# Residual block merging gated convolution, spatial gating and forget-gated causal attention

A Trainium2 kernel in Tile, and a series of changes to it. Each change is traced through the code, then its result is given.

The kernel normalises and transposes `x` into `h_hi` and `h_lo`, then forms each projection as three matmul terms of high and low parts, most of them in column slabs that `slab` loads and splits. Slab work sits in `queue` as generators, and `fill(n)` places n of their steps between the steps of spatial mixing, attention and the convolution's normalisation; `later` delays each `stat` by a few steps. In attention, `score` builds a normalised probability tile, `turned` transposes it, `weigh` accumulates it against V, and `ready` prepares the operands of a later head. The merges then collect three gated branches in `part`, `whole` splits the sum into `m_hi` and `m_lo`, and `out_tiles` multiplies by `w_out` and adds `x`. PE order is fixed by `tc.manual_schedule`; on the other engines, outside the opening block that fixes the Scalar, Vector and GpSimd order too, the framework orders work by priority, data dependencies and slots, which a tile takes at its first write and gives up after its last access.

## The inputs

The reference program's inputs, by name, type and shape:

~~~text
x: float32 [1, 1024, 1024]
norm_g: float32 [1, 1024]
w_in: float32 [1, 1024, 8200]
b_gate: float32 [1, 3072]
conv_w: float32 [1, 31, 512]
conv_b: float32 [1, 512]
conv_norm_g: float32 [1, 512]
conv_norm_b: float32 [1, 512]
w_a: float32 [1, 512, 1024]
gmlp_norm_g: float32 [1, 512]
w_s: float32 [1, 4, 128, 128]
b_s: float32 [1, 4, 128]
w_b: float32 [1, 512, 1024]
q_norm_g: float32 [1, 64]
k_norm_g: float32 [1, 64]
b_f: float32 [1, 8]
w_c: float32 [1, 512, 1024]
w_out: float32 [1, 1024, 1024]
~~~

## The kernel

This version passes the check below.

~~~python
from contextlib import ExitStack
import concourse.bass as bass
import concourse.tile as tile
from concourse import mybir
from concourse.masks import make_identity
from concourse._compat import with_exitstack
F32 = mybir.dt.float32
F32R = mybir.dt.float32r
AF = mybir.ActivationFunctionType
ALU = mybir.AluOpType
PSUM = bass.MemoryType.PSUM
DRAM = bass.MemoryType.DRAM
P = 128
EPS = 1e-6
BIG = 3.0e38
NEG = -1.0e30
LINE = 128
PRIO = 4000
PLAN = (3, 2, 6, 5, 4, 3)
GAPS = (5, 5, 5, 5, 5, 5, 5, 5, 6, 10)
WARM = 15
NPRE = sum(PLAN)
TENSOR = {mybir.EngineType.PE}
START = {mybir.EngineType.PE, mybir.EngineType.Activation, mybir.EngineType.DVE, mybir.EngineType.Pool}
@with_exitstack
def trunk_kernel(ctx, tc, x, norm_g, w_in, b_gate, conv_w, conv_b, conv_norm_g, conv_norm_b,
                 w_a, gmlp_norm_g, w_s, b_s, w_b, q_norm_g, k_norm_g, b_f, w_c, w_out, out):
    nc = tc.nc
    S, D = x.shape[1], x.shape[2]
    DA = conv_b.shape[1]
    DB = gmlp_norm_g.shape[1]
    HD = q_norm_g.shape[1]
    NH = b_f.shape[1]
    DC = NH * HD
    KW = conv_w.shape[1]
    NG = w_s.shape[1]
    NT = S // P
    KC = D // P
    JA, JB, JC = DA // P, DB // P, DC // P
    HALF = 512
    NHALF = S // HALF
    G0 = 0
    A0 = 3 * D
    AZ0 = A0 + 2 * DA
    BU0 = AZ0 + DA
    BV0 = BU0 + DB
    BZ0 = BV0 + DB
    Q0 = BZ0 + DB
    K0 = Q0 + DC
    V0 = K0 + DC
    CZ0 = V0 + DC
    F0 = CZ0 + DC
    x2, w2, out2 = x[0], w_in[0], out[0]
    def f32(ap):
        return ap.bitcast(F32)
    def pool(name, bufs=1, **kw):
        c = ExitStack()
        return c, c.enter_context(tc.tile_pool(name=name, bufs=bufs, **kw))
    const = ctx.enter_context(tc.tile_pool(name="const", bufs=1))
    edge = ctx.enter_context(tc.tile_pool(name="edge", bufs=1, side="right"))
    wpool = ctx.enter_context(tc.tile_pool(name="wpool", bufs=3))
    dram = ctx.enter_context(tc.tile_pool(name="dram", bufs=1, space=DRAM))
    mm_ctx, mm = pool("mm", bufs=2, space=PSUM)
    st_ctx, stp = pool("stp", bufs=1, space=PSUM)
    h_ctx, hpool = pool("hpool")
    h_hi = hpool.tile([P, KC, S], F32R, name="h_hi")
    h_lo = hpool.tile([P, KC, S], F32R, name="h_lo")
    hT = [[t[:, kc] for kc in range(KC)] for t in (h_hi, h_lo)]
    mix_ctx, mixp = pool("mixp")
    mixT = mixp.tile([P, JB, S], F32, name="mixT")
    vo_ctx, vo = pool("vo", bufs=JC, side="right")
    vp = [vo.tile([P, NT, P], F32, name=f"v{p}", tag="vo") for p in range(JC)]
    prep_ctx, prep = pool("prep")
    cv_ctx, cv = pool("cv")
    with tc.high_priority(offset=8 * PRIO):
        nc.scalar.preload_act_table_set("natural_log_exp_and_others")
    ident = const.tile([P, P], F32, name="ident")
    make_identity(nc, ident)
    mask = const.tile([P, P], F32, name="mask")
    nc.gpsimd.memset(mask, 0.0)
    nc.gpsimd.affine_select(out=mask, in_=mask, pattern=[[-1, P]], compare_op=ALU.is_ge,
                            fill=NEG, base=0, channel_multiplier=1)
    ones_ln = const.tile([P, P], F32R, name="ones_ln")
    nc.vector.memset(f32(ones_ln), 1.0 / DA)
    ones_hd = const.tile([P, P], F32R, name="ones_hd")
    nc.vector.memset(f32(ones_hd), 0.0)
    for j in range(P // HD):
        nc.vector.memset(f32(ones_hd[j * HD:(j + 1) * HD, j * HD:(j + 1) * HD]), 1.0 / HD)
    eps = edge.tile([P, 24], F32, name="eps")[:, 0:1]
    nc.vector.memset(eps, EPS)
    NVEC = 42
    vec = const.tile([P, 2 * LINE // 4], F32, name="vec")[:, 0:NVEC]
    cwT = const.tile([P, JA, LINE // 4], F32, name="cwT")[:, :, 0:KW]
    def newton(out_, ms, y0, y2, a, eng=None):
        if eng is None:
            nc.scalar.activation(y2, y0, AF.Square)
        else:
            eng.tensor_tensor(y2, y0, y0, op=ALU.mult)
        nc.vector.scalar_tensor_tensor(a, ms, EPS, y2, op0=ALU.add, op1=ALU.mult)
        nc.vector.tensor_scalar(a, a, -0.5, 1.5, op0=ALU.mult, op1=ALU.add)
        if out_ is not None:
            nc.vector.tensor_tensor(out_, y0, a, op=ALU.mult)
    def rsqrt(out_, ms, y0, y2, a):
        nc.scalar.activation(y0, ms, AF.Ln, bias=eps)
        nc.scalar.activation(y0, y0, AF.Exp, scale=-0.5)
        newton(out_, ms, y0, y2, a)
    KH = 4
    lo_eng = [nc.gpsimd]
    def slab(src, kchunks, c0):
        out_ = []
        v = src.rearrange("(kc p) n -> p kc n", p=P)
        with tc.high_priority(offset=2 * PRIO):
            for k0 in range(0, kchunks, KH):
                raw = wpool.tile([P, KH, P], F32, name="raw", bufs=2)
                nc.sync.dma_start(out=raw, in_=v[:, k0:k0 + KH, c0:c0 + P])
                hi = wpool.tile([P, KH, P], F32R, name="w_hi")
                lo = wpool.tile([P, KH, P], F32R, name="w_lo")
                nc.scalar.copy(hi, raw)
                lo_eng[0].tensor_tensor(lo, raw, f32(hi), op=ALU.subtract)
                out_.append((hi, lo))
        return out_
    def gemm_steps(w, act, evac):
        for hf in range(NHALF):
            ps = mm.tile([P, HALF], F32, name="ps", tag="mm")
            ts = slice(hf * HALF, (hf + 1) * HALF)
            for kc in range(len(w) * KH):
                wk, k = w[kc // KH], kc % KH
                for n, (a, b) in enumerate(((0, 0), (0, 1), (1, 0))):
                    nc.tensor.matmul(ps, lhsT=wk[a][:, k, :], rhs=act[b][kc][:, ts],
                                     start=kc == 0 and n == 0, stop=kc == len(w) * KH - 1 and n == 2)
                if kc == len(w) * KH - 1:
                    evac(hf, ps, ts)
                yield
    def gemm_T(w, act, evac):
        for _ in gemm_steps(w, act, evac):
            pass
    queue, later = [], []
    def fill(n):
        while n > 0 and queue:
            if next(queue[0], 0) == 0:
                queue.pop(0)
                continue
            n -= 1
            for item in list(later):
                item[0] -= 1
                if item[0] == 0:
                    later.remove(item)
                    item[1]()
    def qk_steps(c0, gcol, res):
        w = slab(w2, KC, c0)
        qn = prep.tile([P, S], F32, name="qn", bufs=2)
        res.append(qn)
        def evac(hf, ps, ts):
            raw = qn[:, ts]
            sq = prep.tile([P, HALF], F32, name="sq")
            hi = prep.tile([P, HALF], F32R, name="sqhi")
            lo = prep.tile([P, HALF], F32R, name="sqlo")
            nc.scalar.copy(raw, ps)
            nc.scalar.activation(hi, ps, AF.Square)
            nc.scalar.activation(sq, ps, AF.Square)
            nc.vector.tensor_tensor(lo, sq, f32(hi), op=ALU.subtract)
            def stat():
                y0 = prep.tile([P, HALF], F32, name="y0")
                s2 = prep.tile([P, HALF], F32, name="s2")
                st = stp.tile([P, HALF], F32, name="st", tag="st")
                nc.tensor.matmul(st, lhsT=ones_hd, rhs=hi, start=True, stop=False)
                nc.tensor.matmul(st, lhsT=ones_hd, rhs=lo, start=False, stop=True)
                rsqrt(None, st, y0, s2, s2)
                nc.gpsimd.tensor_tensor(raw, raw, y0, op=ALU.mult)
                nc.vector.scalar_tensor_tensor(raw, raw, vec[:, gcol:gcol + 1], s2,
                                               op0=ALU.mult, op1=ALU.mult)
            later.append([7, stat])
        yield from gemm_steps(w, hT, evac)
    PADC = KW - 1
    glu_d = [dram.tile([P, S], F32, name=f"glu_d{j}") for j in range(JA)]
    acc_d = [dram.tile([P, S], F32, name=f"acc_d{j}") for j in range(JA)]
    accn_d = [dram.tile([P, S], F32, name=f"accn_d{j}") for j in range(JA)]
    glu_done = []
    def glu_steps(j):
        sig = []
        def gate_half(hf, ps, ts):
            sig.append(prep.tile([P, HALF], F32, name="gst", bufs=2))
            ins = nc.scalar.activation(sig[hf], ps, AF.Sigmoid)
            if j == JA - 1 and hf == NHALF - 1:
                with tc.issue_after(ins.ins):
                    nc.scalar.preload_act_table_set("natural_log_exp_and_others")
        def value_half(hf, ps, ts):
            ins = nc.vector.tensor_tensor(sig[hf], ps, sig[hf], op=ALU.mult)
            nc.sync.dma_start(out=glu_d[j][:, ts], in_=sig[hf])
            if hf == NHALF - 1:
                glu_done.append(j)
            if glu_done:
                pace(ins, 6 * (hf + 1))
        yield from gemm_steps(slab(w2, KC, A0 + DA + j * P), hT, gate_half)
        yield from gemm_steps(slab(w2, KC, A0 + j * P), hT, value_half)
    def conv():
        for j in range(JA):
            assert j in glu_done
            for hf in range(NHALF):
                a_in = cv.tile([P, PADC + HALF], F32, name="a_in", bufs=2)
                acc = cv.tile([P, HALF], F32, name="acc")
                if hf == 0:
                    nc.gpsimd.memset(a_in[:, 0:PADC], 0.0)
                    nc.sync.dma_start(out=a_in[:, PADC:PADC + HALF], in_=glu_d[j][:, 0:HALF])
                else:
                    nc.sync.dma_start(out=a_in, in_=glu_d[j][:, hf * HALF - PADC:(hf + 1) * HALF])
                for k in range(KW):
                    if k == 0:
                        nc.vector.tensor_scalar(acc, a_in[:, 0:HALF], cwT[:, j, 0:1], vec[:, j:j + 1],
                                                op0=ALU.mult, op1=ALU.add)
                    else:
                        nc.vector.scalar_tensor_tensor(acc, a_in[:, k:k + HALF], cwT[:, j, k:k + 1], acc,
                                                       op0=ALU.mult, op1=ALU.add)
                    if k == KW - 1:
                        nc.sync.dma_start(out=acc_d[j][:, hf * HALF:(hf + 1) * HALF], in_=acc)
                    yield
    taps = conv()
    LATE = 2 * PRIO
    def pace(ins, n):
        for _ in range(n):
            with tc.issue_after(ins.ins), tc.high_priority(offset=-LATE):
                if next(taps, 0) == 0:
                    return
    wnat = w2.rearrange("(kc p) n -> p kc n", p=P)
    cT_d = dram.tile([NH, S], F32, name="cT_d")
    GATES = [(bi, d) for bi in (2, 1, 0) for d in range(KC) if (bi, d) != (0, 0)]
    gpre = {g: dram.tile([P, S], F32, name=f"gpre{n}") for n, g in enumerate(GATES[:NPRE])}
    def gate_pre(n):
        bi, d = GATES[n]
        def evac(hf, ps, ts):
            st = prep.tile([P, HALF], F32, name="gst", bufs=2)
            nc.scalar.copy(st, ps)
            nc.sync.dma_start(out=gpre[bi, d][:, ts], in_=st)
        yield from gemm_steps(slab(w2, KC, G0 + bi * D + d * P), hT, evac)
    with ExitStack() as ph:
        p0 = ph.enter_context(tc.tile_pool(name="p0", bufs=1))
        p0x = ph.enter_context(tc.tile_pool(name="p0x", bufs=2))
        ps0 = ph.enter_context(tc.tile_pool(name="ps0", bufs=3, space=PSUM))
        NV = DC + NH
        NVP = DC + LINE // 4
        N1 = DC // 2
        gb = p0.tile([P, D], F32, name="gb", tag="gbw")
        bfb = p0.tile([P, LINE // 4], F32, name="bfb")[:, 0:NH]
        fz = p0.tile([P, NT, NH], F32, name="fz")
        def load_x(i):
            xts.append(p0x.tile([P, D], F32, name="xt", bufs=4))
            nc.sync.dma_start(out=xts[i], in_=x2[i * P:(i + 1) * P, :])
        class Weights:
            def __init__(self, c0, n, f0=None):
                self.hi, self.lo, self.raw = [], [], []
                self.n = n if f0 is None else NV
                most = mixT.rearrange("p j s -> p (j s)")[:, 0:(KC - 1) * NV].rearrange("p (k n) -> p k n", n=NV)
                last = p0x.tile([P, NVP], F32, name="wv", bufs=1)
                if f0 is not None:
                    nc.sync.dma_start(out=most[:, :, n:NV], in_=wnat[:, 0:KC - 1, f0:f0 + NH])
                    nc.sync.dma_start(out=last[:, n:NV], in_=wnat[:, KC - 1, f0:f0 + NH])
                for kc in range(KC):
                    wv = most[:, kc] if kc < KC - 1 else last
                    nc.sync.dma_start(out=wv[:, 0:n], in_=wnat[:, kc, c0:c0 + n])
                    self.raw.append(wv[:, 0:self.n])
            def split(self, kc, eng):
                hi = p0x.tile([P, NVP], F32R, name="wv_hi", bufs=KC)[:, 0:self.n]
                lo = p0x.tile([P, NVP], F32R, name="wv_lo", bufs=KC)[:, 0:self.n]
                nc.scalar.copy(hi, self.raw[kc])
                eng.tensor_tensor(lo, self.raw[kc], f32(hi), op=ALU.subtract)
                self.hi.append(hi)
                self.lo.append(lo)
        xts = []
        junk = prep.tile([P, D], F32, name="junk", tag="qn", bufs=2)
        def norm(i, r, pieces):
            xt = xts[i]
            nc.scalar.activation(junk, xt, AF.Square, scale=float(D) ** -0.5, accum_out=r[:, 4:5])
            yield
            nc.scalar.activation(r[:, 0:1], r[:, 4:5], AF.Ln, bias=eps)
            yield
            nc.scalar.activation(r[:, 0:1], r[:, 0:1], AF.Exp, scale=-0.5)
            yield
            newton(r[:, 3:4], r[:, 4:5], r[:, 0:1], r[:, 1:2], r[:, 2:3], nc.vector)
            for c in range(0, D, D // pieces):
                cs = slice(c, c + D // pieces)
                nc.vector.scalar_tensor_tensor(xt[:, cs], xt[:, cs], r[:, 3:4], gb[:, cs], op0=ALU.mult, op1=ALU.mult)
            yield
        def trans(i):
            for j in range(KC // 4):
                tp = ps0.tile([P, 4, P], F32, name="tp")
                for k in range(4):
                    kc = j * 4 + k
                    nc.tensor.transpose(tp[:, k, :], xts[i][:, kc * P:(kc + 1) * P], ident)
                dst = (slice(None), slice(4 * j, 4 * j + 4), slice(i * P, (i + 1) * P))
                nc.scalar.copy(h_hi[dst], tp)
                nc.vector.tensor_tensor(h_lo[dst], tp, f32(h_hi[dst]), op=ALU.subtract)
                yield
        def prod(i, w, lag=0):
            pa = ps0.tile([P, HALF], F32, name="pa", bufs=2)
            pb = mm.tile([P, HALF], F32, name="pb", tag="mm")
            ts = slice(i * P, (i + 1) * P)
            done = 0
            for kc in range(KC):
                todo = [(kc, h_hi, w.hi), (kc, h_lo, w.hi)]
                todo += [(k, h_hi, w.lo) for k in range(max(kc - lag, 0), KC if kc == KC - 1 else kc - lag + 1)]
                for k, a, b in todo:
                    st, sp = done == 0, done == 3 * KC - 1
                    done += 1
                    nc.tensor.matmul(pa[:, 0:N1], lhsT=a[:, k, ts], rhs=b[k][:, 0:N1], start=st, stop=sp)
                    nc.tensor.matmul(pb[:, 0:NV - N1], lhsT=a[:, k, ts], rhs=b[k][:, N1:NV], start=st, stop=sp)
                if kc < KC - 1:
                    yield
            for p in range(JC):
                src = (pa, pb)[p // 2][:, (p % 2) * P:(p % 2 + 1) * P]
                (nc.scalar.copy if p % 2 else nc.vector.tensor_copy)(vp[p][:, i, :], src)
            nc.vector.tensor_tensor(fz[:, i, :], pb[:, N1:N1 + NH], bfb, op=ALU.add)
            yield
        def steps(*gens):
            for g in gens:
                next(g)
        def stat():
            return p0x.tile([P, 5], F32, name="r", bufs=NT)
        with tc.high_priority(offset=8 * PRIO), tc.manual_schedule(engines=START):
            wz = prep.tile([P, HALF], F32R, name="wz", tag="sqlo")
            nc.vector.memset(f32(wz), 0.0)
            wu = stp.tile([P, HALF], F32, name="wu", tag="st")
            load_x(0)
            nc.sync.dma_start(out=gb, in_=norm_g[0:1, :].broadcast_to([P, D]))
            load_x(1)
            wv = Weights(V0, DC, F0)
            nc.sync.dma_start(out=bfb, in_=b_f[0:1, :].broadcast_to([P, NH]))
            load_x(2)
            load_x(3)
            for _ in range(WARM):
                nc.tensor.matmul(wu, lhsT=wz[:, 0:P], rhs=wz, start=True, stop=True)
            ns = [norm(i, stat(), 4 if i == 0 else 2) for i in range(NT)]
            ts_ = [trans(i) for i in range(NT)]
            ps_ = [prod(i, wv, 2 if i == 0 else 0) for i in range(NT)]
            steps(ns[0], ns[0], ns[0], ns[1], ns[0])
            wv.split(0, nc.vector)
            steps(ns[1], ts_[0], ns[1], ts_[0])
            wv.split(1, nc.gpsimd)
            steps(ps_[0], ps_[0], ns[1])
            wv.split(2, nc.gpsimd)
            wv.split(3, nc.vector)
            steps(ps_[0], ps_[0])
            wv.split(4, nc.gpsimd)
            wv.split(5, nc.vector)
            steps(ps_[0])
            wv.split(6, nc.gpsimd)
            wv.split(7, nc.vector)
            steps(ts_[1], ts_[1], ns[2], ns[2], ns[2])
            steps(ps_[0], ps_[1], ps_[0], ps_[1], ns[2], ps_[0], ps_[1], ps_[1], ps_[1], ts_[2], ts_[2], ps_[1])
            for i in range(2, NT):
                if i + 2 < NT:
                    load_x(i + 2)
                if i + 1 < NT:
                    steps(ns[i + 1], ns[i + 1], ns[i + 1])
                steps(ps_[i - 1], ps_[i - 1])
                steps(*[ps_[i]] * 3)
                if i + 1 < NT:
                    steps(ns[i + 1], ps_[i], ps_[i], ts_[i + 1], ts_[i + 1], ps_[i])
                else:
                    steps(*[ps_[i]] * 5)
        order = tc.manual_schedule(engines=TENSOR)
        order.__enter__()
        qk0 = []
        queue += [glu_steps(j) for j in range(JA)]
        fill(2 * KC)
        rows = p0.tile([NVEC, P], F32, name="rows")
        nc.vector.memset(rows, 0.0)
        nc.sync.dma_start(out=rows[0:4], in_=conv_b[0].rearrange("(j p) -> j p", p=P))
        nc.sync.dma_start(out=rows[4:8], in_=conv_norm_g[0].rearrange("(j p) -> j p", p=P))
        nc.sync.dma_start(out=rows[8:12], in_=conv_norm_b[0].rearrange("(j p) -> j p", p=P))
        nc.sync.dma_start(out=rows[12:36], in_=b_gate[0].rearrange("(j p) -> j p", p=P))
        for j in range(2):
            nc.sync.dma_start(out=rows[36:37, j * HD:(j + 1) * HD], in_=q_norm_g[0:1, :])
            nc.sync.dma_start(out=rows[37:38, j * HD:(j + 1) * HD], in_=k_norm_g[0:1, :])
        nc.sync.dma_start(out=rows[38:42], in_=gmlp_norm_g[0].rearrange("(j p) -> j p", p=P))
        cw = p0x.tile([KW, DA], F32, name="cw", tag="wv", bufs=1)
        nc.sync.dma_start(out=cw, in_=conv_w[0])
        pv_ = ps0.tile([P, 4, P], F32, name="pv_", tag="tp")
        nc.tensor.transpose(pv_[:, 0, 0:NVEC], rows, ident[0:NVEC, 0:NVEC])
        nc.vector.tensor_copy(vec, pv_[:, 0, 0:NVEC])
        pc_ = ps0.tile([P, 4, P], F32, name="pc_", tag="tp")
        for j in range(JA):
            nc.tensor.transpose(pc_[:, j, 0:KW], cw[:, j * P:(j + 1) * P], ident[0:KW, 0:KW])
        nc.vector.tensor_copy(cwT, pc_[:, 0:JA, 0:KW])
        lt = [p0.tile([P, NT, NH], F32, name=f"lt{n}") for n in range(4)]
        nc.vector.scalar_tensor_tensor(lt[0], fz, -1.0, fz, op0=ALU.mult, op1=ALU.max)
        nc.scalar.activation(lt[0], lt[0], AF.Exp, scale=-1.0)
        nc.vector.tensor_scalar(lt[1], lt[0], 2.0, None, op0=ALU.add)
        nc.vector.reciprocal(lt[1], lt[1])
        nc.vector.tensor_tensor(lt[1], lt[0], lt[1], op=ALU.mult)
        nc.vector.tensor_tensor(lt[2], lt[1], lt[1], op=ALU.mult)
        nc.vector.tensor_scalar(lt[3], lt[2], 1.0 / 17, None, op0=ALU.mult)
        for n in (15, 13, 11, 9, 7, 5, 3):
            nc.vector.scalar_tensor_tensor(lt[3], lt[3], 1.0 / n, lt[2], op0=ALU.add, op1=ALU.mult)
        nc.vector.scalar_tensor_tensor(lt[3], lt[3], 1.0, lt[1], op0=ALU.add, op1=ALU.mult)
        nc.vector.tensor_scalar(lt[0], fz, 0.0, None, op0=ALU.min)
        nc.vector.scalar_tensor_tensor(lt[3], lt[3], -2.0, lt[0], op0=ALU.mult, op1=ALU.add)
        lfT = p0x.tile([NH, S], F32, name="lfT", tag="xt", bufs=4)
        zer = p0x.tile([NH, S], F32, name="zer", tag="xt", bufs=4)
        nc.gpsimd.memset(zer, 0.0)
        fill(KC)
        for q in range(2):
            pf = ps0.tile([P, 4, P], F32, name="pf", tag="tp")
            for k in range(4):
                nc.tensor.transpose(pf[0:NH, k, :], lt[3][:, 4 * q + k, :], ident)
            nc.vector.tensor_copy(lfT[:, q * HALF:(q + 1) * HALF], pf[0:NH].rearrange("p a b -> p (a b)"))
        cT = p0x.tile([NH, S], F32, name="cT", tag="xt", bufs=4)
        nc.vector.tensor_tensor_scan(out=cT, data0=lfT, data1=zer, initial=0.0, op0=ALU.add, op1=ALU.add)
        nc.vector.tensor_scalar(cT, cT, -float(HD) ** 0.5, None, op0=ALU.mult)
        nc.sync.dma_start(out=cT_d, in_=cT)
        bsb = p0.tile([P, NG, P], F32, name="bsb")
        wsT = p0.tile([P, NG, 2, P], F32R, name="wsT", tag="gbw")
        nc.sync.dma_start(out=bsb.rearrange("p g t -> p (g t)"),
                          in_=b_s[0].rearrange("g t -> (g t)")[None, :].broadcast_to([P, NG * P]))
        ws = p0x.tile([P, NG, P], F32, name="ws", tag="xt", bufs=4)
        nc.sync.dma_start(out=ws, in_=w_s[0].rearrange("g t s -> t g s"))
        nc.gpsimd.affine_select(out=ws, in_=ws, pattern=[[0, NG], [-1, P]], compare_op=ALU.is_ge,
                                fill=0.0, base=0, channel_multiplier=1)
        fill(KC)
        tw = ps0.tile([P, NG, P], F32, name="tw", tag="tp")
        for g in range(NG):
            nc.tensor.transpose(tw[:, g, :], ws[:, g, :], ident)
        nc.scalar.copy(wsT[:, :, 0, :], tw)
        nc.vector.tensor_tensor(wsT[:, :, 1, :], tw, f32(wsT[:, :, 0, :]), op=ALU.subtract)
        fill(1000)
        gates = iter(range(NPRE))
        queue += [qk_steps(Q0, 36, qk0), qk_steps(K0, 37, qk0)] + [gate_pre(next(gates)) for _ in range(PLAN[0])]
        wb = Weights(BV0, DB)
        for kc in range(KC):
            wb.split(kc, nc.vector if kc % 3 else nc.gpsimd)
        def mixing(i):
            ts = slice(i * P, (i + 1) * P)
            tv = ps0.tile([P, HALF], F32, name="tv", tag="pa", bufs=2)
            for kc in range(KC):
                for n, (a, b) in enumerate(((h_hi, wb.hi), (h_hi, wb.lo), (h_lo, wb.hi))):
                    nc.tensor.matmul(tv, lhsT=a[:, kc, ts], rhs=b[kc][:, 0:DB],
                                     start=kc == 0 and n == 0, stop=kc == KC - 1 and n == 2)
            r = p0x.tile([P, 5], F32, name="gr")
            nc.scalar.activation(mixT[:, :, ts], tv.rearrange("p (g t) -> p g t", g=NG), AF.Square,
                                 scale=float(DB) ** -0.5, accum_out=r[:, 4:5])
            rsqrt(r[:, 3:4], r[:, 4:5], r[:, 0:1], r[:, 1:2], r[:, 2:3])
            vg = p0x.tile([P, 2, DB], F32R, name="vg", tag="xt", bufs=4)
            nc.scalar.activation(vg[:, 0], tv, AF.Copy, scale=r[:, 3:4])
            ins = nc.vector.scalar_tensor_tensor(vg[:, 1], tv, r[:, 3:4], f32(vg[:, 0]), op0=ALU.mult,
                                                 op1=ALU.subtract)
            pace(ins, 3)
            yield
            for g0 in range(0, NG, 2):
                pm = ps0.tile([P, 2, 2, P], F32, name="pm", tag="tp")
                for gg in range(2):
                    g = g0 + gg
                    for z in range(2):
                        nc.tensor.matmul(pm[:, gg].rearrange("p a t -> p (a t)"), lhsT=vg[:, z, g * P:(g + 1) * P],
                                         rhs=wsT[:, g].rearrange("p a t -> p (a t)"), start=z == 0, stop=z == 1)
                for gg in range(2):
                    g = g0 + gg
                    dst, gain = mixT[:, g, ts], vec[:, 38 + g:39 + g]
                    nc.vector.scalar_tensor_tensor(dst, pm[:, gg, 1], gain, bsb[:, g], op0=ALU.mult, op1=ALU.add)
                    ins = nc.vector.scalar_tensor_tensor(dst, pm[:, gg, 0], gain, dst, op0=ALU.mult, op1=ALU.add)
            pace(ins, 3)
            yield
        ms = [mixing(i) for i in range(NT)]
        for i in range(NT):
            next(ms[i])
            fill(KC - 2)
            if i:
                next(ms[i - 1])
            fill(2)
        fill(6)
        next(ms[NT - 1])
    with ExitStack() as ph:
        stk = ph.enter_context(tc.tile_pool(name="stk", bufs=2))
        pp = ph.enter_context(tc.tile_pool(name="pp", bufs=3))
        g1 = ph.enter_context(tc.tile_pool(name="g1", bufs=1))
        ps_s = ph.enter_context(tc.tile_pool(name="ps_s", bufs=2, space=PSUM))
        ps_t = ph.enter_context(tc.tile_pool(name="ps_t", bufs=2, space=PSUM))
        ps_v = ph.enter_context(tc.tile_pool(name="ps_v", bufs=1, space=PSUM))
        NPHI, NPLO = 2, 2
        phis = [g1.tile([P, 5, P], F32R, name=f"phi{n}") for n in range(NPHI)]
        plos = [g1.tile([P, 5, P], F32R, name=f"plo{n}") for n in range(NPLO)]
        for t in phis + plos:
            nc.gpsimd.memset(f32(t[:, 0, :]), 0.0)
        kls = [g1.tile([P, S], F32R, name=f"kl{e}") for e in range(2)]
        for e, t in enumerate(kls):
            nc.gpsimd.memset(f32(t[(1 - e) * HD:(2 - e) * HD]), 0.0)
        turn = [0, 0]
        def stack(e, qn, kn):
            own = slice(e * HD, (e + 1) * HD)
            oth = slice((1 - e) * HD, (2 - e) * HD)
            kl = kls[e]
            ka = stk.tile([P, S], F32R, name="ka")
            qa = stk.tile([P, S], F32R, name="qa")
            nc.scalar.copy(ka[own], kn[own])
            nc.scalar.copy(ka[oth], kn[own])
            nc.vector.tensor_copy(qa[own], qn[own])
            for hf in range(NHALF):
                ts = slice(hf * HALF, (hf + 1) * HALF)
                nc.gpsimd.tensor_tensor(qa[oth, ts], qn[own, ts], f32(qa[own, ts]), op=ALU.subtract)
            for hf in range(NHALF):
                ts = slice(hf * HALF, (hf + 1) * HALF)
                nc.gpsimd.tensor_tensor(kl[own, ts], kn[own, ts], f32(ka[own, ts]), op=ALU.subtract)
            return qa, ka, kl, own
        def head_v(h):
            vc = stk.tile([P, NT, 2 * HD], F32R, name="vc")
            vsrc = vp[h // 2][:, :, (h % 2) * HD:(h % 2 + 1) * HD]
            nc.scalar.copy(vc[:, :, 0:HD], vsrc)
            nc.gpsimd.tensor_tensor(vc[:, :, HD:2 * HD], vsrc, f32(vc[:, :, 0:HD]), op=ALU.subtract)
            return vc
        prs, cbs, heads = {}, {}, {}
        def score(h, g, q):
            qa, ka, kl, _ = heads[h][0]
            t = 2 * g + q
            if t == NT - 1:
                cbs[h] = [pp.tile([P, HALF], F32, name=f"cb{n}", bufs=2 - n) for n in range(NHALF)]
                for n, cb in enumerate(cbs[h]):
                    nc.sync.dma_start(out=cb, in_=cT_d[h:h + 1, n * HALF:(n + 1) * HALF].broadcast_to([P, HALF]))
            kl_ = (t + 1) * P
            qs = slice(t * P, (t + 1) * P)
            pt = pp.tile([P, S if g % 2 else S - 2 * P], F32, name=f"pt{g % 2}", bufs=2)
            nm = pp.tile([P, 8], F32, name="nm", bufs=6)
            cb = cbs[h][kl_ > HALF]
            own = slice(t * P % HALF, t * P % HALF + P)
            nc.gpsimd.tensor_tensor(cb[:, own], cb[:, own], mask, op=ALU.add)
            spans = [(0, min(kl_, HALF))] + ([(HALF, kl_ - HALF)] if kl_ > HALF else [])
            for ci, (c0, n) in enumerate(spans):
                w = max(256, n)
                cs = slice(c0, c0 + w)
                s = ps_s.tile([P, HALF], F32, name="s")
                nc.tensor.matmul(s[:, 0:w], lhsT=qa[:, qs], rhs=ka[:, cs], start=True, stop=False)
                nc.tensor.matmul(s[:, 0:w], lhsT=qa[:, qs], rhs=kl[:, cs], start=False, stop=True)
                nc.vector.tensor_tensor_reduce(out=pt[:, c0:c0 + n], in0=s[:, 0:n], in1=cbs[h][ci][:, 0:n],
                                               scale=-float(HD) ** -0.5,
                                               scalar=nm[:, ci - 1:ci] if ci else BIG, op0=ALU.add,
                                               op1=ALU.min, accum_out=nm[:, ci:ci + 1])
            ci = len(spans) - 1
            nc.scalar.activation(pt[:, 0:kl_], pt[:, 0:kl_], AF.Exp, bias=nm[:, ci:ci + 1], scale=-1.0,
                                 accum_out=nm[:, 2:3])
            nc.vector.reciprocal(nm[:, 3:4], nm[:, 2:3])
            nc.gpsimd.tensor_scalar(pt[:, 0:kl_], pt[:, 0:kl_], nm[:, 3:4], 1.0, op0=ALU.mult, op1=ALU.mult)
            prs[h, g, q] = pt
        def turned(h, g, k2):
            blocks = [(2 * k2, 0), (2 * k2, 1)] + ([(2 * k2 + 1, 0)] if k2 < g else []) + [(2 * k2 + 1, 1)]
            n = len(blocks)
            tp = ps_t.tile([P, 4, P], F32, name="tpp")
            for b, (kb, q) in enumerate(blocks):
                nc.tensor.transpose(tp[:, b, :], prs[h, g, q][:, kb * P:(kb + 1) * P], ident)
            phi = phis[turn[0] % NPHI]
            plo = plos[turn[1] % NPLO]
            turn[0] += 1
            turn[1] += 1
            nc.scalar.copy(phi[:, 1:n + 1], tp[:, 0:n])
            ins = nc.vector.tensor_tensor(plo[:, 1:n + 1], tp[:, 0:n], f32(phi[:, 1:n + 1]), op=ALU.subtract)
            pace(ins, 2)
            return phi, plo
        def weigh(h, g, k2, parts):
            vc = heads[h][1]
            if k2 == 0:
                heads[h][3] = ps_v.tile([P, HALF], F32, name="o")
            o = heads[h][3]
            for kk in range(2):
                kb = 2 * k2 + kk
                src = slice(1, 3) if kk == 0 else slice(3, 5) if k2 < g else slice(0, 4, 3)
                for z, part in enumerate(parts):
                    nc.tensor.matmul(o[:, 0:2 * P], lhsT=vc[:, kb, :], rhs=part[:, src, :],
                                     start=kb == 0 and z == 0, stop=kb == 2 * g + 1 and z == 1)
            if k2 == g:
                own, oT = heads[h][0][3], heads[h][2]
                ob = pp.tile([HD, 2 * P], F32, name="ob", bufs=2)
                nc.scalar.copy(ob, o[HD:2 * HD, 0:2 * P])
                nc.vector.tensor_tensor(oT[own, 2 * g * P:(2 * g + 2) * P], o[0:HD, 0:2 * P], ob, op=ALU.add)
        def u_slab(j):
            yield from gemm_steps(slab(w2, KC, BU0 + j * P), hT, lambda hf, ps, ts: nc.vector.tensor_tensor(
                mixT[:, j, ts], ps, mixT[:, j, ts], op=ALU.mult))
        oTs = []
        qks = [qk0] + [[] for _ in range(JC - 1)]
        def ready(h):
            with tc.high_priority(offset=PRIO):
                if h % 2 == 0:
                    oTs.append(vo.tile([P, S], F32, name=f"oT{h // 2}", tag="vo"))
                heads[h] = [stack(h % 2, *qks[h // 2]), head_v(h), oTs[h // 2], None]
        def early(fn, *args):
            with tc.high_priority(offset=PRIO):
                return fn(*args)
        queue += [gate_pre(next(gates)) for _ in range(PLAN[1])]
        fill(7)
        ready(0)
        fill(14)
        early(score, 0, 3, 1)
        fill(4)
        early(score, 0, 3, 0)
        fill(9)
        for p in range(JC):
            if p < JC - 1:
                queue += [qk_steps(Q0 + (p + 1) * P, 36, qks[p + 1]), qk_steps(K0 + (p + 1) * P, 37, qks[p + 1])]
            queue += [gate_pre(next(gates)) for _ in range(PLAN[p + 2])]
        queue += [u_slab(j) for j in range(JB)]
        SCORES = {0: (2, 1), 1: (2, 0), 4: (1, 1), 5: (1, 0), 6: (0, 1), 7: (0, 0), 8: (3, 1), 9: (3, 0)}
        places = [(h, g, k2) for h in range(NH) for g in reversed(range(NT // 2)) for k2 in range(g + 1)]
        PH = len(places) // NH
        parts = {}
        for n in range(len(places) + 2):
            if n >= 2:
                early(weigh, *places[n - 2], parts.pop(n - 2))
            if n == len(places):
                fill(6)
                continue
            if n > len(places):
                continue
            parts[n] = early(turned, *places[n])
            h, at = places[n][0], n % PH
            first = GAPS[at] // 2 if at < PH - 1 else GAPS[at] // 4
            fill(first)
            if at in SCORES:
                g, q = SCORES[at]
                if g < NT // 2 - 1 or h + 1 < NH:
                    early(score, h if g < NT // 2 - 1 else h + 1, g, q)
            if (h % 2 or h == 0) and h + 1 < NH and at == 4:
                ready(h + 1)
            if h % 2 and h + 1 < NH and at == 9:
                ready(h + 2)
            fill(GAPS[at] - first)
        fill(1000)
    for _ in taps:
        pass
    cv_ctx.close()
    prep_ctx.close()
    st_ctx.close()
    mm_ctx.close()
    mm_ctx, mm = pool("mm6", bufs=6, space=PSUM)
    st_ctx, stp = pool("stp2", bufs=2, space=PSUM)
    lo_eng[0] = nc.vector
    NBR = 3 * JA
    br_ctx, br = pool("br", bufs=NBR, side="right")
    gp_ctx, gp = pool("gp", bufs=3, side="right")
    pt_ctx, ptp = pool("ptp", bufs=KC + 1 - JC, side="right")
    zp_ctx, zp = pool("zp", bufs=2, side="right")
    def gated(dst, j, c0, src):
        for b in dst:
            b.append(br.tile([P, S], F32R, name="br", tag="br"))
        def evac(hf, ps, ts):
            z = zp.tile([P, HALF], F32, name="z")
            a = src(hf, ts)
            nc.scalar.activation(z, ps, AF.Silu)
            nc.vector.tensor_tensor(a, a, z, op=ALU.mult)
            nc.scalar.copy(dst[0][j][:, ts], a)
            nc.vector.tensor_tensor(dst[1][j][:, ts], a, f32(dst[0][j][:, ts]), op=ALU.subtract)
        yield from gemm_steps(slab(w2, KC, c0 + j * P), hT, evac)
    part = []
    def gate(bi, d, dst):
        bias = vec[:, 12 + bi * KC + d:13 + bi * KC + d]
        if (bi, d) in gpre:
            for hf in range(NHALF):
                nc.sync.dma_start(out=dst[hf], in_=gpre[bi, d][:, hf * HALF:(hf + 1) * HALF])
                nc.scalar.activation(dst[hf], dst[hf], AF.Sigmoid, bias=bias)
        else:
            gemm_T(slab(w2, KC, G0 + bi * D + d * P), hT,
                   lambda hf, ps, ts: nc.scalar.activation(dst[hf], ps, AF.Sigmoid, bias=bias))
    def gate_tiles():
        return [gp.tile([P, HALF], F32, name="gt") for _ in range(NHALF)]
    def merge_steps(bi, d, b, wm, gt=None, after=None):
        if gt is None:
            gt = gate_tiles()
            gate(bi, d, gt)
        def evac(hf, ps, ts):
            if len(part) == d:
                part.append(vo.tile([P, S], F32, name=f"part{d}", tag="vo") if d < JC else
                            ptp.tile([P, S], F32, name=f"part{d}", tag="pt"))
            if bi == 2:
                nc.vector.tensor_tensor(part[d][:, ts], ps, gt[hf], op=ALU.mult)
            else:
                nc.vector.tensor_tensor(gt[hf], ps, gt[hf], op=ALU.mult)
                nc.vector.tensor_tensor(part[d][:, ts], part[d][:, ts], gt[hf], op=ALU.add)
            if after is not None:
                after(d, ts)
        yield from gemm_steps(slab(wm[0], len(b[0]), d * P), b, evac)
    cc, bb, ab = ([], []), ([], []), ([], [])
    queue += [gated(cc, j, CZ0, lambda hf, ts, j=j: oTs[j][:, ts]) for j in range(JC)]
    queue += [gated(bb, j, BZ0, lambda hf, ts, j=j: mixT[:, j, ts]) for j in range(2)]
    queue += [merge_steps(2, d, cc, w_c) for d in range(KC)]
    fill(6)
    with ExitStack() as ph:
        QT = 256
        n2 = ph.enter_context(tc.tile_pool(name="n2", bufs=1))
        def norm_steps(q):
            ts = slice(q * QT, (q + 1) * QT)
            acc = n2.tile([P, JA, QT], F32, name="acq", bufs=2)
            for j in range(JA):
                nc.sync.dma_start(out=acc[:, j], in_=acc_d[j][:, ts])
            for rnd in range(2):
                sm = n2.tile([P, QT], F32, name="nsum", bufs=2)
                if rnd == 0:
                    nc.gpsimd.tensor_tensor(sm, acc[:, 0], acc[:, 1], op=ALU.add)
                    for j in range(2, JA):
                        nc.gpsimd.tensor_tensor(sm, sm, acc[:, j], op=ALU.add)
                else:
                    nc.scalar.activation(sm, acc[:, 0], AF.Square)
                    for j in range(1, JA):
                        s2 = n2.tile([P, QT], F32, name="ns2")
                        nc.scalar.activation(s2, acc[:, j], AF.Square)
                        nc.vector.tensor_tensor(sm, sm, s2, op=ALU.add)
                hi = n2.tile([P, QT], F32R, name="nhi")
                lo = n2.tile([P, QT], F32R, name="nlo")
                nc.scalar.copy(hi, sm)
                nc.vector.tensor_tensor(lo, sm, f32(hi), op=ALU.subtract)
                yield
                st = stp.tile([P, HALF], F32, name="st2", tag="st")[:, 0:QT]
                nc.tensor.matmul(st, lhsT=ones_ln, rhs=hi, start=True, stop=False)
                nc.tensor.matmul(st, lhsT=ones_ln, rhs=lo, start=False, stop=True)
                if rnd == 0:
                    for j in range(JA):
                        nc.vector.tensor_tensor(acc[:, j], acc[:, j], st, op=ALU.subtract)
            y = [n2.tile([P, QT], F32, name=f"ny{n}") for n in range(2)]
            rsqrt(y[0], st, y[0], y[1], y[1])
            for j in range(JA):
                nc.vector.tensor_tensor(acc[:, j], acc[:, j], y[0], op=ALU.mult)
                nc.scalar.activation(acc[:, j], acc[:, j], AF.Silu,
                                     bias=vec[:, 8 + j:9 + j], scale=vec[:, 4 + j:5 + j])
                nc.sync.dma_start(out=accn_d[j][:, ts], in_=acc[:, j])
        for q in range(S // QT):
            for _ in norm_steps(q):
                fill(16)
    fill(1000)
    an_ctx, anp = pool("anp", bufs=3)
    def norm_half(j):
        def src(hf, ts):
            a = anp.tile([P, HALF], F32, name="an")
            nc.sync.dma_start(out=a, in_=accn_d[j][:, ts])
            return a
        return src
    queue += [gated(bb, j, BZ0, lambda hf, ts, j=j: mixT[:, j, ts]) for j in range(2, JB)]
    queue += [gated(ab, j, AZ0, norm_half(j)) for j in range(2)]
    queue += [merge_steps(1, d, bb, w_b) for d in range(KC)]
    queue += [gated(ab, j, AZ0, norm_half(j)) for j in range(2, JA)]
    fill(1000)
    last = gate_tiles()
    gate(0, 0, last)
    zp_ctx.close()
    an_ctx.close()
    mix_ctx.close()
    h_ctx.close()
    ow_ctx, ow = pool("ow")
    wo = w_out[0].rearrange("(kc p) n -> p kc n", p=P)
    wos = [[ow.tile([P, KC, HALF], F32R, name=f"wo_{n}{nh}") for n in ("hi", "lo")] for nh in range(D // HALF)]
    def load_wo(nh, kc):
        hi, lo = wos[nh]
        raw = ow.tile([P, HALF], F32, name="wo_raw", bufs=3)
        nc.sync.dma_start(out=raw, in_=wo[:, kc, nh * HALF:(nh + 1) * HALF])
        nc.scalar.copy(hi[:, kc], raw)
        nc.vector.tensor_tensor(lo[:, kc], raw, f32(hi[:, kc]), op=ALU.subtract)
    mh_ctx, mhp = pool("mhp", bufs=KC - 4)
    m_hi, m_lo = [], []
    def whole(d, ts):
        if len(m_hi) == d:
            m_hi.append(br.tile([P, S], F32R, name=f"mhi{d}", tag="br") if d < 4 else
                        mhp.tile([P, S], F32R, name=f"mhi{d}", tag="mh"))
            m_lo.append(vo.tile([P, S], F32R, name=f"mlo{d}", tag="vo") if 0 < d <= JC else
                        ptp.tile([P, S], F32R, name=f"mlo{d}", tag="pt"))
        nc.scalar.copy(m_hi[d][:, ts], part[d][:, ts])
        nc.vector.tensor_tensor(m_lo[d][:, ts], part[d][:, ts], f32(m_hi[d][:, ts]), op=ALU.subtract)
    for d in range(KC):
        queue.append(merge_steps(0, d, ab, w_a, last if d == 0 else None, whole))
        fill(1000)
        load_wo(0, d)
    for d in range(KC):
        load_wo(1, d)
    ox_ctx, ox = pool("ox", bufs=5)
    def out_tiles(todo):
        tiles = []
        for nh, i, c, cols in todo:
            xr = ox.tile([P, HALF], F32, name="xr")[:, 0:cols]
            n0 = nh * HALF + c
            nc.sync.dma_start(out=xr, in_=x2[i * P:(i + 1) * P, n0:n0 + cols])
            tiles.append((nh, i, c, cols, xr, mm.tile([P, HALF], F32, name="ops", tag="mm")[:, 0:cols]))
        def products(tl, kcs):
            nh, i, c, cols, xr, ps = tl
            hi, lo = wos[nh]
            ts = slice(i * P, (i + 1) * P)
            for kc in kcs:
                for n, (a, b) in enumerate(((m_hi, hi), (m_hi, lo), (m_lo, hi))):
                    nc.tensor.matmul(ps, lhsT=a[kc][:, ts], rhs=b[:, kc, c:c + cols],
                                     start=kc == 0 and n == 0, stop=kc == KC - 1 and n == 2)
        for tl in tiles:
            products(tl, range(KC - 1))
        for tl in tiles:
            products(tl, range(KC - 1, KC))
            nh, i, c, cols, xr, ps = tl
            nc.vector.tensor_tensor(xr, ps, xr, op=ALU.add)
            n0 = nh * HALF + c
            nc.sync.dma_start(out=out2[i * P:(i + 1) * P, n0:n0 + cols], in_=xr)
    todo = [(nh, i, 0, HALF) for nh in range(D // HALF) for i in range(NT)]
    out_tiles(todo[0:4])
    for tl in todo[4:-1]:
        out_tiles([tl])
    for c in range(0, HALF, HALF // 2):
        out_tiles([(D // HALF - 1, NT - 1, c, HALF // 2)])
    ox_ctx.close()
    mh_ctx.close()
    ow_ctx.close()
    pt_ctx.close()
    gp_ctx.close()
    br_ctx.close()
    vo_ctx.close()
    st_ctx.close()
    mm_ctx.close()
    order.__exit__(None, None, None)
_INS = ['x', 'norm_g', 'w_in', 'b_gate', 'conv_w', 'conv_b', 'conv_norm_g', 'conv_norm_b', 'w_a',
        'gmlp_norm_g', 'w_s', 'b_s', 'w_b', 'q_norm_g', 'k_norm_g', 'b_f', 'w_c', 'w_out']
_OUTS = [((1, 1024, 1024), 'float32')]
def kernel(**inputs):
    import numpy as _np
    import concourse.bacc as _bacc
    import concourse.tile as _tile
    from concourse import mybir as _mybir
    from concourse.bass_utils import run_bass_kernel_spmd as _run
    nc = _bacc.Bacc("TRN2", target_bir_lowering=False, num_devices=1)
    arrays, args = {}, []
    for name in _INS:
        a = _np.ascontiguousarray(inputs[name])
        arrays[f"in_{name}_dram"] = a
        args.append(nc.dram_tensor(f"in_{name}_dram", a.shape, _mybir.dt.from_np(a.dtype), kind="ExternalInput").ap())
    for i, (shape, dtype) in enumerate(_OUTS):
        dt = _mybir.dt.from_np(_np.dtype(dtype))
        args.append(nc.dram_tensor(f"out_{i}_dram", shape, dt, kind="ExternalOutput").ap())
    with _tile.TileContext(nc, schedule_with_timeline_sim=True) as tc:
        trunk_kernel(tc, *args)
    r = _run(nc, [arrays], core_ids=[0])
    got = tuple(r.results[0][f"out_{i}_dram"] for i in range(len(_OUTS)))
    return got[0]
~~~

## The check

Each version is built for the chip and then run in the instruction-level simulator with its race detector on. The run must end, and the outputs must be finite and agree with the reference within bounds. A version can fail by a data race (a PSUM bank conflict among them), a semaphore race, a deadlock, NaN or inf, wrong values, a read of memory that it has not written, or a refusal by the build. The simulator fills memory that was never written with NaN and refuses most reads of bytes that still belong to an earlier tile. Tile gives a tile its slot at its first write; tiles of one tag take their slots in the order in which the code first writes them, while other ready work may be reordered; a deadlock over slots is found when the kernel is built.

## Change 1, to the kernel above

~~~diff
--- before.py
+++ after.py
@@ -597,26 +597,25 @@
         places = [(h, g, k2) for h in range(NH) for g in reversed(range(NT // 2)) for k2 in range(g + 1)]
         PH = len(places) // NH
         parts = {}
-        for n in range(len(places) + 2):
-            if n >= 2:
+        for n in range(len(places) + 1):
+            if n - 2 in parts:
                 early(weigh, *places[n - 2], parts.pop(n - 2))
             if n == len(places):
                 fill(6)
-                continue
-            if n > len(places):
-                continue
+                early(weigh, *places[n - 1], parts.pop(n - 1))
+                break
             parts[n] = early(turned, *places[n])
             h, at = places[n][0], n % PH
-            first = GAPS[at] // 2 if at < PH - 1 else GAPS[at] // 4
+            first = GAPS[at] // 2 if at < PH - 1 else 1
             fill(first)
             if at in SCORES:
                 g, q = SCORES[at]
                 if g < NT // 2 - 1 or h + 1 < NH:
                     early(score, h if g < NT // 2 - 1 else h + 1, g, q)
-            if (h % 2 or h == 0) and h + 1 < NH and at == 4:
+            if at == 3 and h + 1 < NH:
                 ready(h + 1)
-            if h % 2 and h + 1 < NH and at == 9:
-                ready(h + 2)
+            if n and places[n - 1][1] == places[n - 1][2]:
+                early(weigh, *places[n - 1], parts.pop(n - 1))
             fill(GAPS[at] - first)
         fill(1000)
     for _ in taps:
@@ -630,8 +629,8 @@
     lo_eng[0] = nc.vector
     NBR = 3 * JA
     br_ctx, br = pool("br", bufs=NBR, side="right")
-    gp_ctx, gp = pool("gp", bufs=3, side="right")
-    pt_ctx, ptp = pool("ptp", bufs=KC + 1 - JC, side="right")
+    gp_ctx, gp = pool("gp", bufs=4, side="right")
+    pt_ctx, ptp = pool("ptp", bufs=KC - JC, side="right")
     zp_ctx, zp = pool("zp", bufs=2, side="right")
     def gated(dst, j, c0, src):
         for b in dst:
~~~

The change moves each group's closing `weigh` one place earlier, calls `ready(h + 1)` at place 3 of every head but the last, and gives `gp` four buffers and `ptp` `KC - JC`. Two things are to be checked: whether `mlo0` can get a `ptp` slot without waiting on work that itself needs `mlo0`, and whether both `qn` tiles of a pair are fully normalised in program order before `ready` reads them.

`whole(0, ts)` first writes `mlo0`, tag `pt`. With `KC = 8` and `JC = 4`, `ptp` now has 4 slots, filled by `part4` to `part7`; `part0` to `part3` fill the 4 slots of `vo`. A part is freed by its last reader, the subtraction that writes `m_lo[d]`.

So `mlo0` needs one of `part4` to `part7` freed. Freeing `part5` to `part7` takes `mlo5` to `mlo7`, tag `pt`, behind `mlo0` itself. Freeing `part4` takes `mlo4`, a `vo` tile behind `mlo1`. `mlo1` needs one of `part0` to `part3` freed: `part0` waits for `mlo0`, the others for `mlo1` to `mlo3`. The circle closes with 4 of 4 slots held in both pools. Products in `out_tiles` read `m_lo`, so five `xr` tiles stay held and a sixth finds no slot.

`ready(2)`, `ready(4)` and `ready(6)` follow 73, 185 and 297 fill steps of the place loop; the last `stat` of their pairs fires at 46, 174 and 286. The `qn` tiles are normalised; the build stops over `mlo0`.

Verdict: it deadlocks.

Result: the version deadlocked.

~~~text
DeadlockException: Deadlock detected!
Tile xr_9285 (needed by I-9286, InstDMACopy from kernel.py::770) is waiting for a slot of tag 'xr' (without tag= or offset=, a tile's tag is its name) of pool 'ox' (bufs=5); all of that tag's slots are held by xr_9140, xr_9143, xr_9146, xr_9149, xr_9256.
Tile mlo0_8717 (needed by I-8719, InstTensorTensor from kernel.py::757) is waiting for a slot of tag 'pt' of pool 'ptp' (bufs=4); all of that tag's slots are held by part4_7653, part5_7718, part6_7759, part7_7800.
Tile mlo1_8769 (needed by I-8771, InstTensorTensor from kernel.py::757) is waiting for a slot of tag 'vo' of pool 'vo' (bufs=4); all of that tag's slots are held by part0_7431, part1_7508, part2_7549, part3_7612.
If the tiles on a line above must be live at the same time, raise bufs= for their tag or give some of them another tag.
[cut]
~~~

## Change 2, to the kernel above

~~~diff
--- before.py
+++ after.py
@@ -17,7 +17,7 @@
 LINE = 128
 PRIO = 4000
 PLAN = (3, 2, 6, 5, 4, 3)
-GAPS = (5, 5, 5, 5, 5, 5, 5, 5, 6, 10)
+GAPS = (5, 5, 5, 5, 5, 5, 5, 5, 5, 11)
 WARM = 15
 NPRE = sum(PLAN)
 TENSOR = {mybir.EngineType.PE}
@@ -481,9 +481,9 @@
             nc.gpsimd.memset(f32(t[:, 0, :]), 0.0)
         kls = [g1.tile([P, S], F32R, name=f"kl{e}") for e in range(2)]
         for e, t in enumerate(kls):
-            nc.gpsimd.memset(f32(t[(1 - e) * HD:(2 - e) * HD]), 0.0)
+            nc.vector.memset(f32(t[(1 - e) * HD:(2 - e) * HD]), 0.0)
         turn = [0, 0]
-        def stack(e, qn, kn):
+        def stack(e, qn, kn, eng):
             own = slice(e * HD, (e + 1) * HD)
             oth = slice((1 - e) * HD, (2 - e) * HD)
             kl = kls[e]
@@ -494,7 +494,7 @@
             nc.vector.tensor_copy(qa[own], qn[own])
             for hf in range(NHALF):
                 ts = slice(hf * HALF, (hf + 1) * HALF)
-                nc.gpsimd.tensor_tensor(qa[oth, ts], qn[own, ts], f32(qa[own, ts]), op=ALU.subtract)
+                eng.tensor_tensor(qa[oth, ts], qn[own, ts], f32(qa[own, ts]), op=ALU.subtract)
             for hf in range(NHALF):
                 ts = slice(hf * HALF, (hf + 1) * HALF)
                 nc.gpsimd.tensor_tensor(kl[own, ts], kn[own, ts], f32(ka[own, ts]), op=ALU.subtract)
@@ -506,6 +506,7 @@
             nc.gpsimd.tensor_tensor(vc[:, :, HD:2 * HD], vsrc, f32(vc[:, :, 0:HD]), op=ALU.subtract)
             return vc
         prs, cbs, heads = {}, {}, {}
+        last = [None, None]
         def score(h, g, q):
             qa, ka, kl, _ = heads[h][0]
             t = 2 * g + q
@@ -535,7 +536,8 @@
             nc.scalar.activation(pt[:, 0:kl_], pt[:, 0:kl_], AF.Exp, bias=nm[:, ci:ci + 1], scale=-1.0,
                                  accum_out=nm[:, 2:3])
             nc.vector.reciprocal(nm[:, 3:4], nm[:, 2:3])
-            nc.gpsimd.tensor_scalar(pt[:, 0:kl_], pt[:, 0:kl_], nm[:, 3:4], 1.0, op0=ALU.mult, op1=ALU.mult)
+            last[0] = nc.gpsimd.tensor_scalar(pt[:, 0:kl_], pt[:, 0:kl_], nm[:, 3:4], 1.0, op0=ALU.mult,
+                                              op1=ALU.mult)
             prs[h, g, q] = pt
         def turned(h, g, k2):
             blocks = [(2 * k2, 0), (2 * k2, 1)] + ([(2 * k2 + 1, 0)] if k2 < g else []) + [(2 * k2 + 1, 1)]
@@ -573,10 +575,14 @@
         oTs = []
         qks = [qk0] + [[] for _ in range(JC - 1)]
         def ready(h):
-            with tc.high_priority(offset=PRIO):
+            with ExitStack() as c:
+                if h == 0:
+                    c.enter_context(tc.high_priority(offset=PRIO))
+                else:
+                    c.enter_context(tc.issue_after(last[0].ins))
                 if h % 2 == 0:
                     oTs.append(vo.tile([P, S], F32, name=f"oT{h // 2}", tag="vo"))
-                heads[h] = [stack(h % 2, *qks[h // 2]), head_v(h), oTs[h // 2], None]
+                heads[h] = [stack(h % 2, *qks[h // 2], nc.gpsimd if h else nc.vector), head_v(h), oTs[h // 2], None]
         def early(fn, *args):
             with tc.high_priority(offset=PRIO):
                 return fn(*args)
@@ -607,7 +613,7 @@
                 continue
             parts[n] = early(turned, *places[n])
             h, at = places[n][0], n % PH
-            first = GAPS[at] // 2 if at < PH - 1 else GAPS[at] // 4
+            first = GAPS[at] // 2 if at < PH - 1 else 1
             fill(first)
             if at in SCORES:
                 g, q = SCORES[at]
~~~

The change swaps `ready`'s raised priority for `issue_after(last[0].ins)` on later heads, moves head 0's `qa[oth]` subtraction and the `kls` memsets to Vector, and shifts fill counts. Two things are to be checked: whether `last[0]`'s instruction never waits, through `qn` or `vo` slots, on Pool work queued behind it, and whether head 0's `qa[oth]` receives the same residual before `score` reads it.

At place 4 of head 0, `early(score, 0, 1, 1)` runs just before `ready(1)`, so `last[0]` is that score's `nc.gpsimd.tensor_scalar`. The Pool subtractions in `stack` queue behind it, and both `qk0` tiles, which hold both `qn` slots, stay held until those subtractions have read them.

Before this score 22 fill steps run: 8 left from a `gate_pre`, 8 for the next Q slab's first half, 6 of its second. `later.append([7, stat])` at step 16 fires at step 22, so in the fixed PE order the `stat` matmuls stand before the score's. They need `hi`. Accesses to one PSUM bank of a tile are serialised, so `hi` follows `nc.scalar.copy(raw, ps)`, which needs a `qn` slot. The circle is copy, subtractions, `tensor_scalar`, score matmuls, `stat` matmuls, `hi`, copy, with 2 of 2 slots held. `oT0`, claiming a `vo` slot, is first written at place 5, outside it.

Head 0's `qa[oth]` gets the same subtraction on Vector, traced before `score(0, 3, 1)`, so the residual is right. The new `qn` tile never gets a slot.

Verdict: it deadlocks.

Result: the version deadlocked.

~~~text
DeadlockException: Deadlock detected!
Tile cb0_3617 (needed by I-3619, InstDMACopy from kernel.py::516) is waiting for a slot of tag 'cb0' (without tag= or offset=, a tile's tag is its name) of pool 'pp' (bufs=2); all of that tag's slots are held by cb0_2592, cb0_3118.
Tile vc_3443 (needed by I-3444, InstTensorCopy from kernel.py::505) is waiting for a slot of tag 'vc' (without tag= or offset=, a tile's tag is its name) of pool 'stk' (bufs=2); all of that tag's slots are held by vc_2527, vc_2891.
Tile cb1_3618 (needed by I-3620, InstDMACopy from kernel.py::516) is waiting for a slot of tag 'cb1' (without tag= or offset=, a tile's tag is its name) of pool 'pp' (bufs=1); all of that tag's slots are held by cb1_3119.
[cut]
~~~

## Change 3, to the kernel above

~~~diff
--- before.py
+++ after.py
@@ -17,7 +17,7 @@
 LINE = 128
 PRIO = 4000
 PLAN = (3, 2, 6, 5, 4, 3)
-GAPS = (5, 5, 5, 5, 5, 5, 5, 5, 6, 10)
+GAPS = (5, 5, 5, 5, 5, 5, 5, 5, 5, 11)
 WARM = 15
 NPRE = sum(PLAN)
 TENSOR = {mybir.EngineType.PE}
@@ -481,9 +481,9 @@
             nc.gpsimd.memset(f32(t[:, 0, :]), 0.0)
         kls = [g1.tile([P, S], F32R, name=f"kl{e}") for e in range(2)]
         for e, t in enumerate(kls):
-            nc.gpsimd.memset(f32(t[(1 - e) * HD:(2 - e) * HD]), 0.0)
+            nc.vector.memset(f32(t[(1 - e) * HD:(2 - e) * HD]), 0.0)
         turn = [0, 0]
-        def stack(e, qn, kn):
+        def stack(e, qn, kn, eng):
             own = slice(e * HD, (e + 1) * HD)
             oth = slice((1 - e) * HD, (2 - e) * HD)
             kl = kls[e]
@@ -494,7 +494,7 @@
             nc.vector.tensor_copy(qa[own], qn[own])
             for hf in range(NHALF):
                 ts = slice(hf * HALF, (hf + 1) * HALF)
-                nc.gpsimd.tensor_tensor(qa[oth, ts], qn[own, ts], f32(qa[own, ts]), op=ALU.subtract)
+                eng.tensor_tensor(qa[oth, ts], qn[own, ts], f32(qa[own, ts]), op=ALU.subtract)
             for hf in range(NHALF):
                 ts = slice(hf * HALF, (hf + 1) * HALF)
                 nc.gpsimd.tensor_tensor(kl[own, ts], kn[own, ts], f32(ka[own, ts]), op=ALU.subtract)
@@ -506,6 +506,7 @@
             nc.gpsimd.tensor_tensor(vc[:, :, HD:2 * HD], vsrc, f32(vc[:, :, 0:HD]), op=ALU.subtract)
             return vc
         prs, cbs, heads = {}, {}, {}
+        scaled = []
         def score(h, g, q):
             qa, ka, kl, _ = heads[h][0]
             t = 2 * g + q
@@ -535,7 +536,8 @@
             nc.scalar.activation(pt[:, 0:kl_], pt[:, 0:kl_], AF.Exp, bias=nm[:, ci:ci + 1], scale=-1.0,
                                  accum_out=nm[:, 2:3])
             nc.vector.reciprocal(nm[:, 3:4], nm[:, 2:3])
-            nc.gpsimd.tensor_scalar(pt[:, 0:kl_], pt[:, 0:kl_], nm[:, 3:4], 1.0, op0=ALU.mult, op1=ALU.mult)
+            ins = nc.gpsimd.tensor_scalar(pt[:, 0:kl_], pt[:, 0:kl_], nm[:, 3:4], 1.0, op0=ALU.mult, op1=ALU.mult)
+            scaled.append(ins.ins)
             prs[h, g, q] = pt
         def turned(h, g, k2):
             blocks = [(2 * k2, 0), (2 * k2, 1)] + ([(2 * k2 + 1, 0)] if k2 < g else []) + [(2 * k2 + 1, 1)]
@@ -573,10 +575,14 @@
         oTs = []
         qks = [qk0] + [[] for _ in range(JC - 1)]
         def ready(h):
-            with tc.high_priority(offset=PRIO):
+            with ExitStack() as c:
+                if h == 0:
+                    c.enter_context(tc.high_priority(offset=PRIO))
+                else:
+                    c.enter_context(tc.issue_after(scaled[-2]))
                 if h % 2 == 0:
                     oTs.append(vo.tile([P, S], F32, name=f"oT{h // 2}", tag="vo"))
-                heads[h] = [stack(h % 2, *qks[h // 2]), head_v(h), oTs[h // 2], None]
+                heads[h] = [stack(h % 2, *qks[h // 2], nc.gpsimd if h else nc.vector), head_v(h), oTs[h // 2], None]
         def early(fn, *args):
             with tc.high_priority(offset=PRIO):
                 return fn(*args)
@@ -607,7 +613,7 @@
                 continue
             parts[n] = early(turned, *places[n])
             h, at = places[n][0], n % PH
-            first = GAPS[at] // 2 if at < PH - 1 else GAPS[at] // 4
+            first = GAPS[at] // 2 if at < PH - 1 else 1
             fill(first)
             if at in SCORES:
                 g, q = SCORES[at]
~~~

The change queues the Pool work of later heads' `ready` behind `scaled[-2]` instead of raising its priority, moves head 0's `qa[oth]` subtraction and the `kls` memsets to Vector, and shifts fill counts. Two things are to be checked: whether `scaled[-2]` exists and never depends on the `ready` work queued behind it, and whether `qa[oth]` and the zeroed `kls` halves are complete before `score` reads them.

`ready(1)` comes at place 4 of head 0, after five scores, so `scaled[-2]` is that of `score(0, 2, 0)` from place 1. On PE it follows 7 fill steps, all from the 8 left of a `gate_pre`; the next pair's first `qn` copy is at step 16, and `oT0` claims its `vo` slot at place 5. Both `pt0` slots serve head 0's g = 2 scores, so it completes without `ready(1)`.

`ready(2)` queues behind `score(1, 2, 0)`, step 63, and `ready(3)` behind `score(2, 3, 1)`, step 98; the next `qn` copy is step 144. `ready(4)` and `ready(5)` queue behind steps 175 and 210, ahead of the copy at 256. `ready(6)` and `ready(7)` free no `qn` that a later slab claims. No edge closes a circle.

In head 0 the subtraction reads `qn[own]` and `qa[own]`, both from partition 0, so its inputs share a quadrant, which the Trainium skill's "VectorE: DVE Perf Modes" asks for. Tracked dependencies put it and the memsets before `score`. `stack` writes only `kl[own]`, so the zeroed halves stay zero.

Verdict: it passes the check.

Result: the version passed the check.

## Change 4, on top of change 3

~~~diff
--- before.py
+++ after.py
@@ -613,7 +613,7 @@
                 continue
             parts[n] = early(turned, *places[n])
             h, at = places[n][0], n % PH
-            first = GAPS[at] // 2 if at < PH - 1 else 1
+            first = GAPS[at] // 2 if at < PH - 1 else GAPS[at] // 4
             fill(first)
             if at in SCORES:
                 g, q = SCORES[at]
~~~

The change sets the fill count ahead of the last place's score in each head to `GAPS[at] // 4`, which is two steps instead of one. Two things are to be checked: whether `score(h + 1, 3, 0)` still precedes the first `turned` that reads its `prs` entry, and whether the moved matmul step leaves no cycle among PE order, the `scaled[-2]` edge and the `qn` slots.

At place 9, `SCORES` gives (3, 0), and the score for head `h + 1` is traced inside that iteration. Its first reader is `turned(h + 1, 3, 0)` at the top of the next iteration. The two fills at the place still add up to 11, and head 7 makes no such score because `h + 1 < NH` fails. `prs` is therefore filled in time.

The step that now precedes the score is the 47th of each head: steps 47, 103, 159, 215, 271, 327 and 383 of the place loop. `stat` fires at 22 to 46, 150 to 174 and 262 to 286 in strides of 8, never on a moved step. Steps 159 and 271 are plain K-slab matmuls; their `ps` slot needs the Q copies at 144 and 256, whose `qn` slots come free through `ready(3)` and `ready(5)`.

Those two queue at place 9 behind `scaled[-2]`, the place 8 score, at steps 98 and 210. `ready(1)` queues behind step 7, ahead of the copy at 16. No edge points at the moved score, and every edge target precedes the copy that depends on it, so no cycle arises.

Verdict: it passes the check.

Result: the version passed the check.

## Change 5, to the kernel above

~~~diff
--- before.py
+++ after.py
@@ -715,9 +715,11 @@
                 nc.scalar.activation(acc[:, j], acc[:, j], AF.Silu,
                                      bias=vec[:, 8 + j:9 + j], scale=vec[:, 4 + j:5 + j])
                 nc.sync.dma_start(out=accn_d[j][:, ts], in_=acc[:, j])
-        for q in range(S // QT):
-            for _ in norm_steps(q):
-                fill(16)
+        quarters = [norm_steps(q) for q in range(S // QT)]
+        for turn_ in ((0,), (1,), (0,), (1,), (0, 2), (1, 3), (2,), (3,), (2,), (3,)):
+            for q in turn_:
+                next(quarters[q], 0)
+            fill(14)
     fill(1000)
     an_ctx, anp = pool("anp", bufs=3)
     def norm_half(j):
@@ -746,14 +748,15 @@
         nc.sync.dma_start(out=raw, in_=wo[:, kc, nh * HALF:(nh + 1) * HALF])
         nc.scalar.copy(hi[:, kc], raw)
         nc.vector.tensor_tensor(lo[:, kc], raw, f32(hi[:, kc]), op=ALU.subtract)
-    mh_ctx, mhp = pool("mhp", bufs=KC - 4)
+    mh_ctx, mhp = pool("mhp", bufs=KC - 3)
     m_hi, m_lo = [], []
     def whole(d, ts):
         if len(m_hi) == d:
             m_hi.append(br.tile([P, S], F32R, name=f"mhi{d}", tag="br") if d < 4 else
                         mhp.tile([P, S], F32R, name=f"mhi{d}", tag="mh"))
             m_lo.append(vo.tile([P, S], F32R, name=f"mlo{d}", tag="vo") if 0 < d <= JC else
-                        ptp.tile([P, S], F32R, name=f"mlo{d}", tag="pt"))
+                        ptp.tile([P, S], F32R, name=f"mlo{d}", tag="pt") if d else
+                        mhp.tile([P, S], F32R, name="mlo0", tag="mh"))
         nc.scalar.copy(m_hi[d][:, ts], part[d][:, ts])
         nc.vector.tensor_tensor(m_lo[d][:, ts], part[d][:, ts], f32(m_hi[d][:, ts]), op=ALU.subtract)
     for d in range(KC):
@@ -783,7 +786,7 @@
         for tl in tiles:
             products(tl, range(KC - 1, KC))
             nh, i, c, cols, xr, ps = tl
-            nc.vector.tensor_tensor(xr, ps, xr, op=ALU.add)
+            nc.vector.scalar_tensor_tensor(xr, ps, 0.5, xr, op0=ALU.mult, op1=ALU.add)
             n0 = nh * HALF + c
             nc.sync.dma_start(out=out2[i * P:(i + 1) * P, n0:n0 + cols], in_=xr)
     todo = [(nh, i, 0, HALF) for nh in range(D // HALF) for i in range(NT)]
~~~

The change interleaves the four `norm_steps` generators, moves `mlo0` from `ptp` to an enlarged `mhp`, and multiplies `ps` by 0.5 in the final addition of `out_tiles`. Two things are to be checked: whether the value stored to `out2` is the residual sum that the reference defines, and whether every quarter runs to its end with `acq`, `nhi`, `nlo` and `st2` slots freed in an order that cannot block.

The final addition computes `ps * 0.5 + xr`, where the passing code adds `ps` whole. No line of the diff doubles `m_hi`, `m_lo` or `wos`, so the stored value would hold half the product: wrong outputs, but only once the kernel runs.

`norm_steps` yields twice, so three `next` calls finish it, and each quarter appears three times in the turn list. `next(quarters[0], 0)` ends quarter 0 before quarter 2 claims one of the two `acq` slots; each `nhi` and `nlo` is freed by matmuls that precede its successor's in PE order, and each `st2` is read within the `next` that writes it. That place holds.

The third place is space, and it is met first. `mhp` grows from 4 to 5 tiles of 4 KB. When `ox` opens, `const` holds 2.75 KB, `wpool` 16, `ow` 64 + 6, `mhp` 20, `vo` 16, `br` 48, `gp` 6 and `ptp` 20, with about 0.1 for `edge`: nearly 199 KB. The Trainium skill's "SBUF — State Buffer" leaves about 208 KB usable per partition. Roughly 9 KB remain, and `ox` asks for 5 × 2 = 10, so the build refuses that pool.

Verdict: the build refuses it.

Result: the version was refused by the build.

~~~text
ValueError: Not enough space for pool "ox" with 10 kb per partition, max_allocated=0 in MemoryType.SB. There was 9 kb per partition left
  Pool allocated at kernel.py:58
  line 827, in kernel: trunk_kernel(tc, *args)
~~~

## Change 6, on top of change 3

~~~diff
--- before.py
+++ after.py
@@ -494,7 +494,7 @@
             nc.vector.tensor_copy(qa[own], qn[own])
             for hf in range(NHALF):
                 ts = slice(hf * HALF, (hf + 1) * HALF)
-                eng.tensor_tensor(qa[oth, ts], qn[own, ts], f32(qa[own, ts]), op=ALU.subtract)
+                nc.gpsimd.tensor_tensor(qa[oth, ts], qn[own, ts], f32(qa[own, ts]), op=ALU.subtract)
             for hf in range(NHALF):
                 ts = slice(hf * HALF, (hf + 1) * HALF)
                 nc.gpsimd.tensor_tensor(kl[own, ts], kn[own, ts], f32(ka[own, ts]), op=ALU.subtract)
~~~

The change makes `stack` issue the `qa[oth]` subtraction on GpSimd for every head, leaving its `eng` argument unused. Two things are to be checked: whether head 0's `qa[oth]` holds the residual of `qn[own]` before the matmuls in `score` read it, and whether the extra Pool instructions behind `issue_after(scaled[-2])` or in head 0 never stand ahead of work they depend on.

Only `ready(0)` passed `nc.vector` as `eng`; later heads already passed `nc.gpsimd`. The diff therefore moves two instructions, the 512-column halves of head 0's `qa[oth]`. Their inputs `qn[own]` and `qa[own]` were last written on Vector, and their reader is PE, through `lhsT=qa[:, qs]`. Each hop crosses engines, so the framework places a wait. The Trainium skill's "GPSIMD Engine Reference" states that an instruction completes only when all eight cores have finished, so PE sees partitions 64 to 127 whole. The operation is unchanged, and so is the residual.

`ready(0)` takes the `high_priority` branch, with no `issue_after` edge. Its Pool work needs the `qk0` tiles, whose last `stat` fired at step 38 of the 70 taken during mixing, so nothing it needs stands behind it.

`ready(1)` queues behind `score(0, 2, 0)`, which follows 7 steps of the place loop, all left from a `gate_pre`. The chain runs from head 0's subtractions to that score, to `ready(1)`, to the freed `qn` slots, to the copy at step 16. Nothing leads back.

Verdict: it passes the check.

Result: the version passed the check.
